# A change to a kernel

A Trainium2 kernel in raw Bass. Each change is traced through the code before it is run; then its result is given, and at the end why.

## The inputs

From the reference program:

~~~python
D_MODEL = 2048
BATCH = 1
SEQ = 256
DEPTH = 2
N_META = 16
N_A = DEPTH // 2
N_B = DEPTH - N_A
HG_KDIM = 128
HG_HEADS = D_MODEL // HG_KDIM
HG_FDIM = HG_HEADS * HG_KDIM
HG_VDIM = D_MODEL // HG_HEADS
CHUNK = 64
FOX_HEADS = 16
FOX_HDIM = D_MODEL // FOX_HEADS
Q_BLOCK = 128
EPS = 1e-6
MASK_VALUE = -1e30
DEPTH_2 = 1
D_MIX = D_MODEL
CONV_CH = D_MIX // 2
HEAD_DIM = 64
N_Q_HEADS = (D_MIX - CONV_CH) // HEAD_DIM
N_KV_HEADS = 2
GQA_GROUP = N_Q_HEADS // N_KV_HEADS
ATTN_CH = N_Q_HEADS * HEAD_DIM
KV_CH = N_KV_HEADS * HEAD_DIM
IN_COLS = 2 * CONV_CH + ATTN_CH + 2 * KV_CH
CONV_K = 31
WINDOW = 128
BLOCK = 128
ROT_DIM = HEAD_DIM // 4
ROPE_THETA = 500000.0
N_KEYS = 128
N_EXPERTS = N_KEYS * N_KEYS
PEER_HEADS = 8
PEER_KEY_DIM = 256
PEER_HALF = PEER_KEY_DIM // 2
PEER_TOPK = 16
PEER_CHUNK = 128
_drawn_inputs = setup_inputs
def setup_inputs(seed=0):
    out = dict(first_inputs(seed))
    for name, value in second_inputs(seed + 1).items():
        if name != "x":
            out[name + "_2"] = value
    return out
def setup_inputs(seed=0):
    import zlib
    import numpy as np
    out = dict(_drawn_inputs(seed))
    spreads = {}
    factors = {'gamma_lb': 3.989,
     'a_out_norm': 2.921,
     'kv_norm': 5.494,
     'fox_b_f': 3.08,
     'fox_k_norm': 7.097,
     'b_norm': 5.394,
     'b_q_norm': 7.122,
     'norm1_g_2': 9.299,
     'conv_ln_g_2': 28.96,
     'conv_ln_b_2': 30.04,
     'q_norm_g_2': 31.841,
     'k_norm_g_2': 32.836,
     'attn_sinks_2': 57.656,
     'norm2_g_2': 21.488,
     'b_in_2': 8.0,
     'conv_dw_b_2': 8.0}
    for name, (base, spread) in spreads.items():
        noise = np.random.default_rng([zlib.crc32(name.encode()), seed]).standard_normal(out[name].shape)
        drawn = base * np.exp(spread * noise) if base else spread * noise
        out[name] = __import__('jax').numpy.asarray(drawn.astype(out[name].dtype))
    for name, factor in factors.items():
        out[name] = (out[name] * factor).astype(out[name].dtype)
    return out
~~~

## The kernel

This version passes the check below. Parts that the changes do not touch are left out, as marked.

~~~python
from contextlib import ExitStack
import numpy as np
import concourse.bass as bass
from concourse import mybir
ALU = mybir.AluOpType
ACT = mybir.ActivationFunctionType
F32 = mybir.dt.float32
F32R = mybir.dt.float32r
BF16 = mybir.dt.bfloat16
U32 = mybir.dt.uint32
I32 = mybir.dt.int32
AX_X = mybir.AxisListType.X
P = 128
D = 2048
KT = D // P
META = 16
SEQ = 256
L = META + SEQ
# ... lines 19 to 21 left out
CH = 64
NCH = SEQ // CH
MID = CH // 2 - 1
CONV_T = 8
# ... lines 26 to 31 left out
T_HGRN = 0
T_AOUT = T_HGRN + 4 * HEADS
T_KV = T_AOUT + KT
T_FORGET = T_KV + 2 * HEADS
T_QZ = T_FORGET + 1
T_BOUT = T_QZ + 2 * HEADS
T_CONV = T_BOUT + KT
T_SWK = T_CONV + 2 * CONV_T
T_SWV = T_SWK + 1
T_SWQ = T_SWV + 1
T_WOUT = T_SWQ + 8
# ... lines 43 to 49 stand in the diff
N_UP = (SEG - EARLY, SEG)
UP_AT = (EARLY, 0)
UP_BEFORE = (0, SEG - EARLY)
T_U = [TILES, TILES + N_UP[0] + SEG]
# ... lines 54 to 59 stand in the diff
                  ("k_norm", HEADS), ("b_norm", KT), ("q_norm", HEADS), ("norm1", KT), ("b_in", 26),
                  ("conv_w", CONV_T * TAPS), ("conv_b", CONV_T), ("ln_g", CONV_T), ("ln_b", CONV_T),
                  ("swq_g", 1), ("swk_g", 1), ("norm2", KT), ("b_f", 1), ("sinks", 16)):
# ... lines 63 to 65 left out
CONSTS = {}
# ... lines 67 to 77 left out
def constants():
    c = np.zeros((P, N_CONSTS), np.float32)
    def put(name, a):
        at, n = CONSTS[name]
# ... lines 82 to 88 left out
    for base in (0, HD):
# ... lines 90 to 122 left out
def static(v):
    return isinstance(v, int)
def need(eng, sem, value):
    if not static(value) or value > 0:
        eng.wait_ge(sem, value)
def within(i, n):
    return not static(i) or 0 <= i < n
class Chain:
    def __init__(self, eng, sem):
        self.eng, self.sem, self.base, self.n = eng, sem, 0, 0
# ... lines 133 to 136 left out
    def run(self, body, full, count, tail):
        for i in range(full + 1):
            before = self.n
            body(i)
        per = self.n - before
        total = self.base + self.n
        with self.eng.Fori(full + 1, count) as i:
            self.base, self.n = total + (i - (full + 1)) * per, 0
            body(i)
            assert self.n == per
        self.base, self.n = total + (count - full - 1) * per, 0
        for i in range(count, count + tail):
            body(i)
class Named:
    pass
class Tile:
    def __init__(self, base, i, s, turn=4):
# ... lines 154 to 163 stand in the diff
        return t
def build(nc, hT_in, params_in, consts_in, masks_in, pos_in, keys_in, w_in, u_in, v_in, out):
    with ExitStack() as ctx:
        def sem(name):
            return ctx.enter_context(nc.semaphore(name))
        def tensor(stack, name, shape, dt=F32, **kw):
            return stack.enter_context(nc.sbuf_tensor(name, shape, dt, **kw))
        params = tensor(ctx, "params", [P, N_PARAMS])
        consts = tensor(ctx, "consts", [P, N_CONSTS])
        rinv = tensor(ctx, "rinv", [P, L])
# ... lines 174 to 188 left out
        hT = tensor(ctx, "hT", [P, KT, L])
        with ExitStack() as st:
# ... lines 191 to 198 stand in the diff
        with ExitStack() as st:
            (g.qr, g.fr, g.vr, g.zr, g.qs, g.fg, g.kk, g.zs, g.sq_q, g.sq_f, g.sq_z, g.logf, g.cum, g.dmid, g.dlast,
             g.e_mid, g.e_nmid, g.e_cum, g.e_last, g.qi, g.ki, g.qe, g.ks, g.osq, g.lnv, g.rn, g.on, g.mm) = (
                tensor(st, "g_" + name, [P, L]) for name in ("qr", "fr", "vr", "zr", "qs", "fg", "kk", "zs", "sq_q",
                                                             "sq_f", "sq_z", "logf", "cum", "dmid", "dlast", "e_mid",
                                                             "e_nmid", "e_cum", "e_last", "qi", "ki", "qe", "ks",
                                                             "osq", "lnv", "rn", "on", "mm"))
# ... lines 206 to 265 left out
        e.gates = tensor(ctx, "e_gates", [P, 3, SEQ, 2], BF16)
        e.iota = tensor(ctx, "e_iota", [P, SUBKEYS], BF16)
        SPREAD_BYTES = STEP * (SUBKEYS + 4 * SEG)
        with ExitStack() as st:
            e.row = tensor(st, "e_row", [P, 2, STEP, SUBKEYS], BF16)
# ... lines 271 to 285 stand in the diff
            r.keys = tensor(st, "r_keys", [P, 2 * PEER_HEADS, P])
            r.qT = tensor(st, "r_qT", [P, SEQ])
# ... lines 288 to 299 left out
        def par(name, j=0, n=1, rows=P):
            at = PARAMS[name][0]
            return params[0:rows, bass.ds(at + j, n)]
        def con(name, rows=P):
            at, n = CONSTS[name]
# ... lines 305 to 315 left out
        def at3(t, j, cols=slice(None)):
            return t[:, bass.ds(j, 1), cols]
        def one3(ap):
            return ap.rearrange("p (a n) -> p a n", a=1)
# ... lines 320 to 322 left out
        w_lo_done = [sem("w_lo_done0"), sem("w_lo_done1")]
        halves_done = sem("halves_done")
        evacuated = sem("evacuated")
        x_hi_done = sem("x_hi_done")
        x_split = sem("x_split")
# ... lines 328 to 337 left out
        cols_all, cols_q = slice(0, L), slice(META, L)
        block = ctx.enter_context(nc.Block())
        def split_hi(act, t):
            act.wait_ge(w_loaded[t.q], 16 * t.m + 16)
            for half in range(2):
                need(act, halves_done, 2 * t.n + half - 3 if not static(t.n) or t.n not in RESUMED else 2 * T_CONV)
                act.activation(whi[:, (2 * t.q + half) % 4, :], raw[:, t.q, half * 1024:(half + 1) * 1024],
                               ACT.Copy).then_inc(w_hi_done, 1)
        def split_lo(eng, t, half):
            eng.wait_ge(w_hi_done, 2 * t.k + half + 1)
            slot, at = (2 * t.q + half) % 4, slice(half * 1024, (half + 1) * 1024)
            eng.tensor_tensor(wlo[:, t.q, at], raw[:, t.q, at], whi[:, slot, :].bitcast(F32),
                              ALU.subtract).then_inc(w_lo_done[half], 1)
        def project(te, t, x, cols, skipped=0, ps=None):
# ... lines 352 to 354 left out
            for half in range(2):
                te.wait_ge(w_lo_done[half], t.k + 1)
                if static(t.n) and t.n in FIRST:
                    te.wait_ge(x_split, SPLITS[t.n] - (8 if half == 0 else 0))
                slot = (2 * t.q + half) % 4
                for k in range(8):
                    kk = half * 8 + k
                    hi, lo = whi[:, slot, k * P:(k + 1) * P], wlo[:, t.q, kk * P:(kk + 1) * P]
                    te.matmul(ps, hi, x[0][:, kk, cols], start=(kk == 0), stop=False)
# ... lines 364 to 370 stand in the diff
            ps = bank[t.q % 2][:, 0:n]
            for kk in range(KT):
                last = te.matmul(ps, raw[:, t.q, kk * P:(kk + 1) * P], x[:, kk, 0:n], start=(kk == 0),
                                 stop=(kk == KT - 1))
                if kk % 8 == 7:
                    last.then_inc(halves_done, 1)
        def landed(eng, t):
            eng.wait_ge(halves_done, 2 * t.n + 2)
        def proj_ps(t, n):
            return bank[t.q % 2][:, 0:n]
        SUM = bank[2]
        def out_steps(base, i, s):
# ... lines 383 to 415 stand in the diff
            def body(i):
                for s in range(4):
                    j, t = out_steps(base, i, s)
                    if splits_next(base, j):
                        split_hi(act, t.next())
                    if within(j - 1, KT):
                        act.wait_ge(evacuated, t.n)
# ... lines 423 to 426 left out
                        else:
                            act.activation(at3(y[0], j - 1, slice(0, n)), at3(hT, j - 1, cols), ACT.Copy,
                                           scale=par(gain, j - 1)).then_inc(x_hi_done, 1)
# ... lines 430 to 441 left out
        def out_vector(ve, ch, spec, halves):
            base, _, cols, gain, y, nroot = spec
            n = cols.stop - cols.start
            def body(i):
                for s in range(4):
                    j, t = out_steps(base, i, s)
                    if within(j - 1, KT):
# ... lines 449 to 455 stand in the diff
                        ve.wait_ge(x_hi_done, SPLITS[base] + j)
                        ve.scalar_tensor_tensor(at3(y[1], j - 1, slice(0, n)), at3(hT, j - 1, cols),
                                                par(gain, j - 1), at3(y[0], j - 1, slice(0, n)).bitcast(F32),
                                                ALU.mult, ALU.subtract).then_inc(x_split, 1)
                    if within(j - 1, KT):
# ... lines 461 to 465 left out
                            ins = ve.tensor_tensor(root[:, 0:n], root[:, 0:n], sq2[:, (s - 1) % 2, 0:n], ALU.add)
# ... lines 467 to 474 stand in the diff
        ROOT_AFTER = {T_AOUT: 2, T_BOUT: 3, T_WOUT: 4}
        def out_pool(po, ch, spec, halves):
            base = spec[0]
            def body(i):
                for s in range(4):
# ... lines 480 to 490 stand in the diff
        fg_done = sem("fg_done")
# ... lines 492 to 519 left out
        def hgrn_tensor(te, ch):
# ... lines 521 to 528 left out
            def body(h):
# ... lines 530 to 544 left out
                if within(p, HEADS):
# ... lines 546 to 551 left out
                    for c_ in range(NCH + 1):
                        cs, rows, _ = span(c_)
# ... lines 554 to 579 left out
                if within(p, HEADS):
                    te.wait_ge(states_done, h)
                    for c_ in range(1, NCH + 1):
                        cs, _, _ = span(c_)
# ... lines 584 to 648 left out
        def hgrn_vector(ve, ch):
# ... lines 650 to 671 left out
            def body(h):
# ... lines 673 to 727 left out
                if within(p, HEADS):
                    ve.wait_ge(ds_done, h)
                    ch.link(ve.tensor_copy(g.state[:, 0, :], B_DS[:, 0:P]))
                    for c_ in range(1, NCH):
                        end = META + CH * c_ - 1
# ... lines 733 to 741 left out
            def body(h):
                for s in range(4):
                    split_lo(po, Tile(T_HGRN, h, s).next(), 1)
# ... lines 745 to 752 left out
            def body(i):
                for u in range(2):
                    h = 2 * i + u
                    if within(h, HEADS):
                        project(te, Tile(T_KV, i, 2 * u), xa, cols_all)
                        project(te, Tile(T_KV, i, 2 * u + 1), xa, cols_all)
                        te.wait_ge(ksq_done, h + 1)
                        need(te, krn_done, h)
                        if static(h) and h == 0:
                            te.wait_ge(root_done, 2)
                        te.matmul(SUM[:, 0:L], con("ones"), f.ksq[:], start=True, stop=True).then_inc(ksum_done, 1)
# ... lines 764 to 839 left out
            def body(i):
                for s in range(4):
                    split_lo(po, Tile(T_KV, i, s).next(), 1)
# ... lines 843 to 1018 left out
            def body(i):
                for s in range(4):
                    t = Tile(T_CONV, i, s)
                    if static(t.n) and t.n == T_CONV:
                        te.wait_ge(xn1_done, KT)
                    project_fp32(te, t, xn1, SEQ)
            ch.run(body, 0, CONV_T // 2, 0)
        def conv_scalar(act, ch):
            def body(i):
                for u in range(2):
                    j = 2 * i + u
                    if within(j - 1, CONV_T):
                        act.wait_ge(evacuated, Tile(T_CONV, i, 2 * u).n)
                        need(act, hconv_done, j - 1)
                        act.activation(c.sg[:], c.gr[:], ACT.Sigmoid, bias=par("b_in", CONV_T + j - 1))\
                            .then_inc(csig_done, 1)
                    if within(j - 1, CONV_T):
                        side_products(act, j)
# ... lines 1037 to 1104 left out
            def body(i):
                for s in range(4):
                    if s % 2 and within(2 * i + s // 2 - 1, CONV_T):
                        side_sum(po, 2 * i + s // 2)
            ch.run(body, 1, CONV_T // 2, 0)
        NQ = 8
        NSLOT = 2 + NQ
        S = Named()
# ... lines 1113 to 1119 left out
        B_RO, B_SA, B_SB, B_TA, B_TB = bank[3], bank[4], bank[5], bank[6], bank[7]
        B_SCS, B_TR = (B_SA, B_SB), (B_TA, B_TB)
        half_p = (slice(0, HD), slice(HD, P))
        def swa_tensor(te, ch):
            for s in range(NSLOT + 6):
# ... lines 1125 to 1165 left out
                if 0 <= j < NQ:
# ... lines 1167 to 1171 left out
                    te.matmul(B_RO[:, 0:SEQ], c.mask[:, MASK_S:MASK_S + P], c.qn[:], start=True, stop=True).then_inc(S.q_rot, 1)
# ... lines 1173 to 1183 left out
                if 0 <= j < NQ:
# ... lines 1185 to 1189 left out
                            last = te.transpose(B_TR[hh][:, n * P:(n + 1) * P], c.pr[hh][:, n * P:(n + 1) * P],
                                                con("ident"))
# ... lines 1192 to 1197 stand in the diff
                    act.activation(c.sg[:], c.gr[:], ACT.Sigmoid, bias=par("b_in", 2 * CONV_T - 1))\
                        .then_inc(csig_done, 1)
                    side_products(act, CONV_T)
                    act.wait_ge(S.table, 1)
                    act.activation(c.sin[:], c.t1[:], ACT.Sin)
                    act.activation(c.cos[:], c.mm[:], ACT.Sin).then_inc(S.table, 1)
                if s == 1:
                    act.wait_ge(evacuated, T_SWK + 1)
                    act.activation(c.k1[:], c.kr[:], ACT.Identity, bias=par("b_in", 24))
                    act.activation(c.ksq[:], c.kr[:], ACT.Square, bias=par("b_in", 24)).then_inc(S.k_bias, 1)
                if s == 2:
                    act.wait_ge(evacuated, T_SWK + 2)
# ... lines 1210 to 1213 left out
                if s == 3:
                    act.wait_ge(S.mean, 1)
                    act.activation(c.mu[:], B_TB[:, 0:SEQ], ACT.Copy, scale=1.0 / (CONV_T * P)).then_inc(S.mu, 1)
# ... lines 1217 to 1224 left out
                if s == 5:
                    act.wait_ge(S.var, CONV_T)
# ... lines 1227 to 1232 stand in the diff
                    need(act, S.o, j)
                    for hh in range(2):
                        last = act.activation(c.pt[hh][:], B_TR[hh][:, 0:3 * P].rearrange("p (a b) -> p a b", a=3),
                                              ACT.Copy)
# ... lines 1237 to 1243 left out
                if 0 <= j < NQ:
                    act.wait_ge(evacuated, T_SWQ + j + 1)
# ... lines 1246 to 1249 left out
                if s - 1 in CONV_SLOTS:
                    act.wait_ge(S.soft, CONV_SLOTS.index(s - 1) + 1)
                    act.activation(c.csig[:], c.gr[:], ACT.Exp, scale=-1.0).then_inc(S.csig, 1)
# ... lines 1253 to 1261 left out
                if s in CONV_SLOTS:
                    k = CONV_SLOTS.index(s)
# ... lines 1264 to 1271 stand in the diff
                    tp = Tile(T_CONV, 0, 2 * CONV_T - 1)
                    landed(ve, tp)
                    ve.wait_ge(csig_done, CONV_T - 1)
                    ve.tensor_tensor(c.gr[:], proj_ps(tp, SEQ), rinv[:, 0:SEQ], ALU.mult).then_inc(evacuated, 1)
# ... lines 1276 to 1286 left out
                    ve.tensor_scalar(c.mm[:], c.t1[:], 0.5, None, ALU.mult).then_inc(S.table, 1)
                    conv_steps(ve, ch, CONV_T // 2, 0, True)
                if s == 1:
                    landed(ve, Tile(T_SWK, 0, 0))
                    ve.tensor_tensor(c.kr[:], proj_ps(Tile(T_SWK, 0, 0), SEQ), rinv[:, 0:SEQ], ALU.mult)\
                        .then_inc(evacuated, 1)
# ... lines 1293 to 1296 left out
                if s == 2:
                    landed(ve, Tile(T_SWV, 0, 0))
                    ve.tensor_tensor(c.vr[:], proj_ps(Tile(T_SWV, 0, 0), SEQ), rinv[:, 0:SEQ], ALU.mult)\
                        .then_inc(evacuated, 1)
# ... lines 1301 to 1305 left out
                if 0 <= j < NQ:
                    tq = Tile(T_SWQ, 0, j)
# ... lines 1308 to 1313 stand in the diff
                    ve.scalar_tensor_tensor(c.gr[:], c.cys[k % 2], -1.0, c.ar[:], ALU.mult, ALU.max)\
                        .then_inc(S.soft, 1)
                if s in CONV_SLOTS:
                    k = CONV_SLOTS.index(s)
# ... lines 1318 to 1321 left out
                    ve.tensor_scalar(c.ct[:], c.cys[k % 2], -40.0, None, ALU.max).then_inc(S.ct, 1)
# ... lines 1323 to 1333 left out
                if s == 3:
# ... lines 1335 to 1337 left out
                    ve.tensor_tensor(c.cv[:], c.cv[:], one3(c.mu[:]).broadcast_to([P, CONV_T, SEQ]),
                                     ALU.subtract).then_inc(S.cen, 1)
# ... lines 1340 to 1346 stand in the diff
                    need(ve, S.tr, j)
                    for hh in range(2):
# ... lines 1349 to 1370 left out
                                                None, ALU.mult)
                    last.then_inc(S.pr, 1)
# ... lines 1373 to 1379 stand in the diff
            ve.tensor_tensor(dst[:], dst[:], c.t1[:], ALU.add).then_inc(done, 1)
        S.q_f_k = sem("s_k_f")
        c.csqs = [c.csq[:], c.acc[:]]
        c.cys = [c.cy[:], c.sg[:]]
# ... lines 1384 to 1389 stand in the diff
        (R.sub, R.top, R.soft) = (
            sem("r_" + name) for name in ("sub", "top", "soft"))
        B_SUB = (bank[3], bank[4])
        R_BANKS = (0, 1, 5, 6)
# ... lines 1394 to 1403 left out
        def route_tensor(te, ch):
            te.wait_ge(rinv_done, 3)
            te.wait_ge(evacuated, T_PEERQ)
            def body(i):
                for s in range(TURN):
                    t, p = route_tile(i, s), s % HEAD
                    project(te, t, xb, slice(0, SEQ), skipped=2, ps=route_ps(t.q))
                    if p - 1 in KEY_AT:
                        w = KEY_AT.index(p - 1)
                        j = 2 * head_of(i, s) + w
                        te.wait_ge(evacuated, t.n)
                        need(te, R.top, j - 1)
                        for n in range(2):
                            last = te.matmul(one3(B_SUB[w][:, n * P:(n + 1) * P]),
                                             r.qT[:, n * P:(n + 1) * P], at3(r.keys, j), start=True, stop=True)
                        last.then_inc(R.sub, 1)
            ch.run(body, 0, 4, 0)
        def keep(act, t, h, p):
            u = 4 * h + UP_KEPT[p]
            act.wait_ge(evacuated, t.n + 1)
            lone(act)
            act.activation(at3(e.coef, u), one3(e.hid[:, UP_KEPT[p] % 2, :]), ACT.Gelu).then_inc(kept, 1)
        def route_scalar(act, ch):
            def body(i):
                for s in range(TURN):
                    split_hi(act, route_tile(i, s).next())
                    if s and (s - 1) % HEAD in UP_KEPT:
                        keep(act, route_tile(i, s - 1), head_of(i, s - 1), (s - 1) % HEAD)
                    if s == 0 and (not static(i) or i):
                        keep(act, route_tile(i - 1, TURN - 1), head_of(i - 1, TURN - 1), HEAD - 1)
# ... lines 1434 to 1440 left out
        def route_vector(ve, ch):
# ... lines 1442 to 1472 left out
            def evacuate(t, h, p):
# ... lines 1474 to 1480 left out
                ve.tensor_tensor(dst, route_ps(t.q), rinv[:, 0:SEQ], ALU.mult).then_inc(evacuated, 1)
# ... lines 1482 to 1486 left out
            def body(i):
                for s in range(TURN):
# ... lines 1489 to 1504 left out
                        sub_top(h, 1)
# ... lines 1506 to 1512 stand in the diff
            positions()
            split_lo(ve, Tile(T_U[0], 0, 1).next(), 0)
            gather(PEER_HEADS - 1, 0)
            split_lo(ve, Tile(T_U[0], 0, 2).next(), 0)
# ... lines 1517 to 1532 left out
        def top8(ve, ch, src, val, idx, tile=None):
# ... lines 1534 to 1551 left out
            def body(i):
                for s in range(TURN):
                    split_lo(po, route_tile(i, s).next(), 1)
# ... lines 1555 to 1557 left out
        spread, spread_in = sem("spread"), sem("spread_in")
        gelu_done, coef_done = sem("gelu_done"), sem("coef_done")
        coef_hi_done, coef_split = sem("coef_hi_done"), sem("coef_split")
        flushed, stored = sem("flushed"), sem("stored")
        STEPS = SEQ // STEP
# ... lines 1563 to 1570 left out
        def slots_scalar(act, ch):
            act.wait_ge(slots_tr, 1)
            for w in range(2):
                act.activation(e.slots[:, w, :, :],
# ... lines 1575 to 1598 stand in the diff
            need(te, spread_in, at - 1)
            if g_ and q < 2:
                te.wait_ge(flushed, 8 * (g_ - 1) + FLUSHED_AT[3 + b] + 1)
# ... lines 1602 to 1605 left out
            last.then_inc(spread, 1)
        def up_project(te, t, ps):
            for half in range(2):
                te.wait_ge(w_lo_done[half], t.k + 1)
                slot = (2 * t.q + half) % 4
                for k in range(8):
                    kk = half * 8 + k
                    hi, lo = whi[:, slot, k * P:(k + 1) * P], wlo[:, t.q, kk * P:(kk + 1) * P]
                    te.matmul(ps, hi, xb[0][:, kk, 0:SEQ], start=(kk == 0), stop=False)
                    te.matmul(ps, hi, xb[1][:, kk, 0:SEQ], start=False, stop=False)
# ... lines 1616 to 1639 stand in the diff
            if g_ == 0:
                act.wait_ge(multiplied, q + 1)
            else:
                act.wait_ge(spread, q + g_ * STEPS + 1)
            act.activation(e.coef[:, first:SEG, q * STEP:(q + 1) * STEP],
                           S_BANKS[q % 2][:].rearrange("p (c e) -> p e c", c=STEP)[:, first:SEG, :], ACT.Copy)\
                .then_inc(spread_in, 1)
        def multiply_kept(ve, q):
            ve.wait_ge(spread, q + 1)
            if q == 0:
                ve.wait_ge(kept, EARLY)
# ... lines 1651 to 1672 stand in the diff
                    if within(j, N_UP[g_]):
                        split_hi(act, t.next())
                    act.wait_ge(evacuated, t.n - g_ * SEG)
                    need(act, coef_done, j - 2 + UP_BEFORE[g_])
                    act.activation(e.act[:, (s + 1) % 2, :], e.hid[:, (s + 1) % 2, :], ACT.Gelu)\
# ... lines 1678 to 1693 stand in the diff
                             ALU.is_equal)
            ve.wait_ge(one_set, at + 1)
            for w in range(3):
                last = ve.tensor_tensor(pairs(e.col[:, b, w, :, :]), pairs(e.one[:, b, :, :]),
                                        per_token(e.gates[:, w, now, :], SEG), ALU.mult)
            last.then_inc(cols_set, 1)
# ... lines 1700 to 1705 left out
        def gate_parts(ve, ch):
# ... lines 1707 to 1712 left out
            ch.link(ve.tensor_tensor(e.rest[:, 1, :], e.rest[:, 0, :], e.gates[:, 1, :, 0], ALU.subtract))
            ch.link(ve.tensor_copy(e.gates[:, 2, :, :], twice(e.rest[:, 1, :])))
        def both_lo(ve, t):
# ... lines 1716 to 1764 stand in the diff
                    ve.wait_ge(gelu_done, j + UP_BEFORE[g_])
                    k = UP_AT[g_] + j - 1
                    ve.tensor_tensor(at3(e.coef, k), one3(e.act[:, (s + 1) % 2, :]), at3(e.coef, k),
# ... lines 1768 to 1774 stand in the diff
            return not static(i) or t.n < TILES_ALL
        def down_tensor(te, ch, g_):
            te.wait_ge(evacuated, T_V[g_] - g_ * SEG)
# ... lines 1778 to 1780 left out
            def body(i):
                for s in range(4):
                    j, t = 4 * i + s, Tile(T_V[g_], i, s)
                    te.wait_ge(coef_split, j + 1 + g_ * SEG)
                    final = static(j) and j == SEG - 1
                    for half in range(2):
                        te.wait_ge(w_lo_done[half], t.k + 1)
# ... lines 1788 to 1796 left out
                        last.then_inc(halves_done, 1)
            ch.run(body, 0, SEG // 4 - 1, 1)
        def down_scalar(act, ch, g_):
            def coef_hi(j, b):
                act.activation(one3(e.coef_hi[:, b, :]), at3(e.coef, j), ACT.Copy).then_inc(coef_hi_done, 1)
            act.wait_ge(coef_done, UP_BEFORE[g_] + N_UP[g_])
            coef_hi(0, 0)
            def body(i):
                for s in range(4):
                    j, t = 4 * i + s, Tile(T_V[g_], i, s)
                    if within_all(t.next(), i):
                        split_hi(act, t.next())
                    if within(j + 1, SEG):
                        act.wait_ge(halves_done, 2 * t.n)
                        lone(act)
                        coef_hi(j + 1, (s + 1) % 2)
            ch.run(body, 0, SEG // 4 - 1, 1)
        def down_vector(ve, ch, g_):
            def coef_lo(j, b):
# ... lines 1816 to 1819 left out
            def body(i):
                for s in range(4):
                    j, t = 4 * i + s, Tile(T_V[g_], i, s)
                    if within_all(t.next(), i):
                        both_lo(ve, t.next())
                    if within(j + 1, SEG):
                        coef_lo(j + 1, (s + 1) % 2)
# ... lines 1827 to 1835 left out
        def _(sp):
# ... lines 1837 to 1874 left out
        def _(te):
# ... lines 1876 to 1891 left out
        def _(act):
# ... lines 1893 to 1904 left out
            act.wait_ge(S.m, NQ)
            act.wait_ge(S.cm, CONV_T)
# ... lines 1907 to 1913 left out
        def _(ve):
# ... lines 1915 to 1921 left out
            out_vector(ve, ch, OUT[1], (0,))
# ... lines 1923 to 1929 stand in the diff
                down_vector(ve, ch, g_)
            flush(ve, SEGS - 1)
        @block.gpsimd
        def _(po):
            ch = Chain(po, pool_chain)
            hgrn_pool(po, ch)
            out_pool(po, ch, OUT[0], (1,))
            kv_pool(po, ch)
            qz_pool(po, ch)
# ... lines 1939 to 1945 stand in the diff
def kernel(**inputs):
# ... lines 1947 to 1977 left out
    def put(name, v):
        at, n = PARAMS[name]
# ... lines 1980 to 2014 left out
~~~

## The check

Each version is built for the chip and then run in the instruction-level simulator with its race detector on. The run must end, and the outputs must be finite and agree with the reference within bounds. A version can fail by a data race, a semaphore race, a deadlock, NaN or inf, wrong values, a read of memory that it has not written, or a refusal by the build. The simulator fills memory that was never written with NaN and refuses most reads of bytes that still belong to an earlier tile.

## Change 1, to the kernel above

~~~diff
--- before.py
+++ after.py
@@ -43,7 +43,7 @@
 T_PEERQ = T_WOUT + KT
 EARLY = 32
 TILES = T_PEERQ + 2 * PEER_HEADS + EARLY
-NATIVE = T_PEERQ - T_CONV
+NATIVE = T_WOUT - T_CONV
 SUBKEYS = 128
 SEGS = 2
 SEG = SUBKEYS // SEGS
@@ -54,6 +54,7 @@
 T_V = [T_U[g] + N_UP[g] for g in range(SEGS)]
 TILES_ALL = T_V[1] + SEG
 STEP = 8
+N_ACT = 18
 PARAMS = {}
 _at = 0
 for _name, _n in (("a_norm", KT), ("gamma0", KT), ("gamma1", KT), ("a_out_norm", HEADS), ("kv_norm", KT),
@@ -154,10 +155,10 @@
         self.q = (base + s) % 4
         self.m = i * (turn // 4) + (base + s) // 4
         self.n = 4 * self.m + self.q
-        self.k = self.n - (NATIVE if base >= T_PEERQ else 0)
+        self.k = self.n - (NATIVE if base >= T_WOUT else 0)
     def next(self):
         t = Tile.__new__(Tile)
-        t.k = T_CONV if static(self.n) and self.n == T_PEERQ - 1 else self.k + 1
+        t.k = T_CONV if static(self.n) and self.n == T_WOUT - 1 else self.k + 1
         t.q = (self.q + 1) % 4
         t.m = self.m + (self.q == 3)
         t.n = self.n + 1
@@ -191,8 +192,6 @@
             xn1 = tensor(st, "xn1", [P, KT, SEQ])
         xb = (tensor(ctx, "xb_hi", [P, KT, L], F32R), tensor(ctx, "xb_lo", [P, KT, L], F32R))
         innermost = ExitStack()
-        with ExitStack() as st:
-            xn2 = tensor(st, "xn2", [P, KT, SEQ])
         xa = (tensor(innermost, "xa_hi", [P, KT, L], F32R), tensor(innermost, "xa_lo", [P, KT, L], F32R))
         bank = [ctx.enter_context(nc.psum_tensor(f"bank{i}", [P, 512], F32)) for i in range(8)]
         g = Named()
@@ -271,15 +270,15 @@
             e.one = tensor(st, "e_one", [P, 2, STEP, SEG], BF16)
             e.col = tensor(st, "e_col", [P, 2, 3, STEP, SEG], BF16)
             with ExitStack() as s2:
-                e.act = tensor(s2, "e_act", [P, 2, SEQ])
+                e.coef_lo = tensor(s2, "e_coef_lo", [P, 2, SEQ], F32R)
             with ExitStack() as s2:
-                e.coef_lo = tensor(s2, "e_coef_lo", [P, 2, SEQ], F32R)
+                e.act = tensor(s2, "e_act", [P, N_ACT, SEQ])
         with ExitStack() as st:
-            st.enter_context(nc.sbuf_tensor("e_skip", [P, SPREAD_BYTES + 2 * SEQ], F32))
+            st.enter_context(nc.sbuf_tensor("e_skip", [P, SPREAD_BYTES + N_ACT * SEQ], F32))
             e.coef = tensor(st, "e_coef", [P, SEG, SEQ])
         r = Named()
         with ExitStack() as st:
-            st.enter_context(nc.sbuf_tensor("r_skip", [P, SPREAD_BYTES + 2 * SEQ + EARLY * SEQ], F32))
+            st.enter_context(nc.sbuf_tensor("r_skip", [P, SPREAD_BYTES + N_ACT * SEQ + EARLY * SEQ], F32))
             e.e1 = tensor(st, "e_e1", [P, GROUPS, SLOTS])
             e.e2 = tensor(st, "e_e2", [P, GROUPS, SLOTS])
             e.gate = tensor(st, "e_gate", [P, GROUPS, SLOTS])
@@ -364,7 +363,7 @@
                     te.matmul(ps, hi, x[1][:, kk, cols], start=False, stop=False)
                     last = te.matmul(ps, lo, x[0][:, kk, cols], start=False, stop=(kk == KT - 1))
                 last.then_inc(halves_done, 1)
-        RESUMED = (T_PEERQ, T_PEERQ + 1)
+        RESUMED = (T_WOUT, T_WOUT + 1)
         def project_fp32(te, t, x, n):
             te.wait_ge(evacuated, t.n - 1)
             te.wait_ge(w_loaded[t.q], 16 * t.m + 16)
@@ -383,33 +382,25 @@
             j = 4 * i + s
             return j, Tile(base, i, s)
         OUT = ((T_AOUT, xb, cols_all, "kv_norm", xa, 1), (T_BOUT, xa, cols_q, "norm1", xn1, 3),
-               (T_WOUT, xn2, cols_q, "norm2", xb, 4))
-        SPLITS = {T_HGRN: 16, T_AOUT: 32, T_KV: 48, T_QZ: 64, T_BOUT: 80, T_WOUT: 80, T_PEERQ: 96}
+               (T_WOUT, xa, cols_q, "norm2", xb, 4))
+        SPLITS = {T_HGRN: 16, T_AOUT: 32, T_KV: 48, T_QZ: 64, T_BOUT: 80, T_WOUT: 96, T_PEERQ: 112}
         FIRST = (T_AOUT, T_KV, T_QZ, T_BOUT, T_PEERQ)
         SQ_BEFORE = {T_AOUT: 4, T_BOUT: 4 + 16, T_WOUT: 4 + 32}
         def out_tensor(te, ch, spec):
             base, x, cols, _, _, _ = spec
             n = cols.stop - cols.start
-            if base == T_WOUT:
-                te.wait_ge(S.cm, CONV_T)
-                te.wait_ge(S.m, NQ)
+            if base not in FIRST:
+                te.wait_ge(x_split, SPLITS[base])
             def body(i):
                 for s in range(4):
-                    if base == T_WOUT:
-                        project_fp32(te, Tile(base, i, s), x, n)
-                    else:
-                        project(te, Tile(base, i, s), x, slice(0, n))
+                    project(te, Tile(base, i, s), x, slice(0, n))
             ch.run(body, 0, KT // 4, 0)
             te.wait_ge(sq_added, ADDED_BEFORE[base] + KT)
             te.wait_ge(root_done, {T_AOUT: 1, T_BOUT: 2, T_WOUT: 3}[base])
             te.matmul(SUM[:, 0:n], con("ones"), root[:, 0:n], start=True, stop=True).then_inc(sum_done, 1)
         xn1_done = sem("xn1_done")
         def splits_next(base, j):
-            if base == T_AOUT:
-                return within(j, KT)
-            if base == T_BOUT:
-                return within(j, KT - 1)
-            return static(j) and j == KT - 1
+            return within(j, KT - 1 if base == T_BOUT else KT)
         def out_scalar(act, ch, spec):
             base, _, cols, gain, y, _ = spec
             n = cols.stop - cols.start
@@ -449,7 +440,7 @@
                         ve.wait_ge(halves_done, 2 * t.n)
                         ve.tensor_tensor(at3(hT, j - 1, cols), one3(bank[(t.q + 3) % 4 % 2][:, 0:n]),
                                          at3(hT, j - 1, cols), ALU.add).then_inc(evacuated, 1)
-                    if base != T_WOUT and splits_next(base, j):
+                    if splits_next(base, j):
                         for half in halves:
                             split_lo(ve, t.next(), half)
                     if within(j - 1, KT) and base != T_BOUT:
@@ -467,8 +458,7 @@
                         ins.then_inc(sq_added, 1)
                     if static(j) and j == KT:
                         break
-            if base != T_WOUT:
-                ve.wait_ge(w_lo_done[0], base + 1)
+            ve.wait_ge(w_lo_done[0], base + 1 if base < T_WOUT else T_CONV + 1)
             ch.run(body, 1, 3, 2)
             ve.wait_ge(root_done, ROOT_AFTER[base])
             ve.reciprocal(rinv[:, 0:n], root[:, 0:n]).then_inc(rinv_done, 1)
@@ -480,11 +470,7 @@
                     if splits_next(base, 4 * i + s):
                         for half in halves:
                             split_lo(po, Tile(base, i, s).next(), half)
-            if base == T_WOUT:
-                po.wait_ge(w_lo_done[0], T_CONV)
-                body(KT // 4 - 1)
-            else:
-                ch.run(body, 0, 3, 1)
+            ch.run(body, 0, 3, 1)
         zeros_l = zt[:]
         masks_f, masks_c, masks_r = sem("masks_f"), sem("masks_c"), sem("masks_r")
         gates_done = sem("gates_done")
@@ -1192,6 +1178,8 @@
                     last.then_inc(S.tr, 1)
         def swa_scalar(act, ch):
             for s in range(NSLOT + 6):
+                if s == NSLOT - 1:
+                    split_hi(act, Tile(T_SWK, 0, s).next())
                 if s == 0:
                     act.wait_ge(evacuated, T_SWK)
                     act.wait_ge(hconv_done, CONV_T - 1)
@@ -1227,6 +1215,10 @@
                     ch.link(act.activation(c.lnv[:], B_TA[:, 0:SEQ], ACT.Ln, bias=con("eps"),
                                            scale=1.0 / (CONV_T * P)))
                     act.activation(c.rstd[:], c.lnv[:], ACT.Exp, scale=-0.5).then_inc(S.rstd, 1)
+                if s - 2 in CONV_SLOTS:
+                    k = CONV_SLOTS.index(s - 2)
+                    act.wait_ge(S.cm, k + 1)
+                    act.activation(xa[0][:, k, 0:SEQ], c.cm[:], ACT.Copy).then_inc(x_hi_done, 1)
                 j = s - 7
                 if 0 <= j < NQ:
                     act.wait_ge(S.tr, j + 1)
@@ -1264,8 +1256,18 @@
                     act.wait_ge(S.ct, k + 1)
                     ch.link(act.activation(c.kr[:], c.ct[:], ACT.Exp, scale=-1.0))
                     act.activation(c.ar[:], c.kr[:], ACT.Ln, bias=con("one")).then_inc(S.cy, 1)
+                j = s - 8
+                if 0 <= j < NQ:
+                    act.wait_ge(S.m, j + 1)
+                    act.activation(xa[0][:, CONV_T + j, 0:SEQ], c.mm[:], ACT.Copy).then_inc(x_hi_done, 1)
         CONV_SLOTS = [6 + k for k in range(CONV_T)]
         def swa_vector(ve, ch):
+            xcount = [0]
+            def lo_part(tile_k, src):
+                xcount[0] += 1
+                ve.wait_ge(x_hi_done, SPLITS[T_BOUT] + xcount[0])
+                ve.tensor_tensor(xa[1][:, tile_k, 0:SEQ], src, xa[0][:, tile_k, 0:SEQ].bitcast(F32),
+                                 ALU.subtract).then_inc(x_split, 1)
             for s in range(NSLOT + 6):
                 t = Tile(T_SWK, 0, s)
                 if s == 0:
@@ -1308,6 +1310,8 @@
                     landed(ve, tq)
                     need(ve, S.q_bias, j)
                     ve.tensor_tensor(c.qr[:], proj_ps(tq, SEQ), rinv[:, 0:SEQ], ALU.mult).then_inc(evacuated, 1)
+                if s - 2 in CONV_SLOTS:
+                    lo_part(CONV_SLOTS.index(s - 2), c.cm[:])
                 if s - 1 in CONV_SLOTS:
                     k = CONV_SLOTS.index(s - 1)
                     ve.wait_ge(S.cy, k + 1)
@@ -1340,7 +1344,8 @@
                 j = s - 8
                 if 0 <= j < NQ:
                     ve.wait_ge(S.o, j + 1)
-                    ve.tensor_copy(xn2[:, CONV_T + j, :], B_RO[:, SEQ:2 * SEQ]).then_inc(S.m, 1)
+                    ve.wait_ge(x_split, SPLITS[T_BOUT] + xcount[0])
+                    ve.tensor_copy(c.mm[:], B_RO[:, SEQ:2 * SEQ]).then_inc(S.m, 1)
                 j = s - 6
                 if 0 <= j < NQ:
                     ve.wait_ge(S.sc, j + 1)
@@ -1373,7 +1378,11 @@
                 if s - 1 in CONV_SLOTS:
                     k = CONV_SLOTS.index(s - 1)
                     ve.wait_ge(S.csig, k + 1)
-                    ve.tensor_tensor(xn2[:, k, :], c.cys[k % 2], c.csig[:], ALU.mult).then_inc(S.cm, 1)
+                    need(ve, x_split, SPLITS[T_BOUT] + xcount[0])
+                    ve.tensor_tensor(c.cm[:], c.cys[k % 2], c.csig[:], ALU.mult).then_inc(S.cm, 1)
+                j = s - 8
+                if 0 <= j < NQ:
+                    lo_part(CONV_T + j, c.mm[:])
         def rotary(ve, ch, src, dst, done):
             ve.tensor_tensor(dst[:], src[:], c.cos[:], ALU.mult)
             ch.link(ve.tensor_tensor(c.t1[:], B_RO[:, 0:SEQ], c.sin[:], ALU.mult))
@@ -1384,6 +1393,9 @@
         S.soft, S.csig = sem("s_soft"), sem("s_csig")
         def swa_pool(po, ch):
             for s in range(NSLOT):
+                if s == NSLOT - 1:
+                    for half in range(2):
+                        split_lo(po, Tile(T_SWK, 0, s).next(), half)
                 if s == 0:
                     side_sum(po, CONV_T)
         R = Named()
@@ -1506,7 +1518,7 @@
                     if p == 5:
                         candidates()
             ve.tensor_copy(e.iota[:], con("iota"))
-            ve.wait_ge(w_lo_done[0], T_CONV + 1)
+            ve.wait_ge(w_lo_done[0], T_PEERQ + 1 - NATIVE)
             ch.run(body, 1, 4, 0)
             split_lo(ve, Tile(T_U[0], 0, 0).next(), 0)
             evacuate(Tile(T_U[0] - 1, 0, 0), PEER_HEADS - 1, HEAD - 1)
@@ -1575,24 +1587,41 @@
                                bank[3][:, w * SEQ:(w + 1) * SEQ].rearrange("p (a b) -> p a b", b=1)
                                .broadcast_to([P, SEQ, 2]), ACT.Copy)
             act.activation(e.slot_gate, bank[4][:, 0:SEQ], ACT.Copy).then_inc(slots_in, 1)
-        AHEAD = 12
         S_BANKS = (bank[3], bank[4])
-        UP_BANKS = (2, 7, 5, 6, 0, 1)
-        FLUSHED_AT = {b: n for n, b in enumerate((2, 3, 4, 7, 5, 6, 0, 1))}
-        def up_bank(j):
-            return UP_BANKS[j // 2] if j < AHEAD else UP_BANKS[j % 4]
-        def up_ps(j):
-            half = j % 2 if j < AHEAD else 0
-            return bank[up_bank(j)][:, half * SEQ:(half + 1) * SEQ]
+        U_BANKS = R_BANKS
+        FIRST_UP = T_U[1] % 4
+        FLUSHED_AT = {b: n for n, b in enumerate((U_BANKS[FIRST_UP], 3, U_BANKS[(FIRST_UP + 1) % 4], 4,
+                                                  U_BANKS[(FIRST_UP + 2) % 4], U_BANKS[(FIRST_UP + 3) % 4], 2, 7))}
+        STATIC_UP = 32
+        def up_ps(q):
+            return bank[U_BANKS[q % 4]][:, 0:SEQ]
         UP_FIRST = (3, 0)
-        STEPS_A_TILE = 4
         def steps_of(g_, j):
             k = j - UP_FIRST[g_]
-            return range(k * STEPS_A_TILE, (k + 1) * STEPS_A_TILE) if 0 <= k < STEPS // STEPS_A_TILE else ()
-        def late_of(g_, j):
-            start = UP_FIRST[g_] + STEPS // STEPS_A_TILE
-            done = lambda i: 0 if i < start else min(4 * (i - start + 1), i)
-            return range(done(j - 1), done(j))
+            upto = lambda k: min((8 * k + 4) // 5, STEPS)
+            return range(upto(k), upto(k + 1)) if k >= 0 else ()
+        def up_plan(g_):
+            last = max(j for j in range(STATIC_UP) if steps_of(g_, j))
+            end = STATIC_UP if N_UP[g_] == STATIC_UP else STATIC_UP - 1
+            plan, hid, act, gated = [], 0, 0, 0
+            for j in range(end + 1):
+                gates = range(gated, min(gated + 5, act) if last < j < end else act if j == end else gated)
+                gated = gates.stop
+                hids, acts = [], []
+                while act < hid and (act < N_ACT or act - N_ACT < gated):
+                    acts.append(act)
+                    act += 1
+                while j >= UP_FIRST[g_] and hid < j and (hid < N_ACT + 2 or hid - N_ACT - 2 < gated) and hid - 2 < act:
+                    hids.append(hid)
+                    hid += 1
+                    while act < hid and (act < N_ACT or act - N_ACT < gated):
+                        acts.append(act)
+                        act += 1
+                rest = range(gated, j if j == end else gated)
+                gated = rest.stop
+                plan.append((gates, hids, acts, rest))
+            assert hid == act == gated == end
+            return plan
         def spread_step(te, g_, q):
             b, at = q % 2, q + g_ * STEPS
             te.wait_ge(cols_set, at + 1)
@@ -1616,24 +1645,23 @@
                     last = te.matmul(ps, lo, xb[0][:, kk, 0:SEQ], start=False, stop=(kk == KT - 1))
                 last.then_inc(halves_done, 1)
         def up_tensor(te, ch, g_):
-            for j in range(16):
+            for j in range(STATIC_UP):
                 if j == UP_FIRST[0] and g_ == 0:
                     slots_tensor(te, ch)
                 t = Tile(T_U[g_], j // 4, j % 4)
-                if j >= AHEAD:
-                    te.wait_ge(evacuated, T_U[g_] - g_ * SEG + 2 * (j - AHEAD + 1))
-                elif g_:
-                    te.wait_ge(flushed, 8 * (g_ - 1) + FLUSHED_AT[up_bank(j)] + 1)
-                elif up_bank(j) in R_BANKS:
-                    te.wait_ge(evacuated, T_U[0])
-                up_project(te, t, up_ps(j))
+                if g_ and j < 4:
+                    te.wait_ge(flushed, 8 * (g_ - 1) + FLUSHED_AT[U_BANKS[t.q]] + 1)
+                else:
+                    te.wait_ge(evacuated, t.n - g_ * SEG - 3)
+                up_project(te, t, up_ps(t.q))
                 for q in steps_of(g_, j):
                     spread_step(te, g_, q)
-            with te.Fori(4, N_UP[g_] // 4) as i:
-                for s in range(4):
-                    t = Tile(T_U[g_], i, s)
-                    te.wait_ge(evacuated, t.n - g_ * SEG - 3)
-                    up_project(te, t, up_ps(AHEAD + s))
+            if N_UP[g_] > STATIC_UP:
+                with te.Fori(STATIC_UP // 4, N_UP[g_] // 4) as i:
+                    for s in range(4):
+                        t = Tile(T_U[g_], i, s)
+                        te.wait_ge(evacuated, t.n - g_ * SEG - 3)
+                        up_project(te, t, up_ps(t.q))
         multiplied = sem("multiplied")
         def spread_in_of(act, g_, q):
             first = EARLY if g_ == 0 else 0
@@ -1651,22 +1679,24 @@
             now = e.coef[:, 0:EARLY, q * STEP:(q + 1) * STEP]
             ve.tensor_tensor(now, S_BANKS[q % 2][:].rearrange("p (c e) -> p e c", c=STEP)[:, 0:EARLY, :], now,
                              ALU.mult).then_inc(multiplied, 1)
-        def gelu(act, g_, j, b):
+        def gelu(act, g_, j):
             act.wait_ge(evacuated, T_U[g_] - g_ * SEG + j + 1)
-            need(act, coef_done, j - 1 + UP_BEFORE[g_])
-            act.activation(e.act[:, b, :], e.hid[:, b, :], ACT.Gelu).then_inc(gelu_done, 1)
+            need(act, coef_done, (j - N_ACT + 1 if j >= N_ACT else 0) + UP_BEFORE[g_])
+            act.activation(e.act[:, j % N_ACT, :], e.hid[:, j % 2, :], ACT.Gelu).then_inc(gelu_done, 1)
         def up_scalar(act, ch, g_):
-            for j in range(16):
+            for j, (_, _, acts, _) in enumerate(up_plan(g_)):
                 if j == UP_FIRST[0] and g_ == 0:
                     slots_scalar(act, ch)
-                if g_ or j >= UP_FIRST[0]:
+                if j < STATIC_UP and (g_ or j >= UP_FIRST[0]):
                     split_hi(act, Tile(T_U[g_], j // 4, j % 4).next())
                 if j == 0 and g_:
                     act.wait_ge(coef_split, SEG * g_)
+                for k in acts:
+                    gelu(act, g_, k)
                 for q in steps_of(g_, j):
                     spread_in_of(act, g_, q)
-                for k in late_of(g_, j):
-                    gelu(act, g_, k, k % 2)
+            if N_UP[g_] == STATIC_UP:
+                return
             def body(i):
                 for s in range(4):
                     j, t = 4 * i + s, Tile(T_U[g_], i, s)
@@ -1678,16 +1708,13 @@
                         .then_inc(gelu_done, 1)
                     if static(j) and j == N_UP[g_]:
                         break
-            with act.Fori(4, N_UP[g_] // 4) as i:
+            with act.Fori(STATIC_UP // 4, N_UP[g_] // 4) as i:
                 body(i)
             body(N_UP[g_] // 4)
         def operands(ve, g_, q):
             b, at = q % 2, q + g_ * STEPS
             now = slice(q * STEP, (q + 1) * STEP)
-            if g_ == 0 and q >= 2:
-                multiply_kept(ve, q - 2)
-            else:
-                need(ve, spread, at - 1)
+            need(ve, spread, at - 1)
             ve.tensor_tensor(pairs(e.one[:, b, :, :]), keys(g_ * SEG, SEG), per_token(e.slots[:, 1, now, :], SEG),
                              ALU.is_equal).then_inc(one_set, 1)
             ve.tensor_tensor(pairs(e.row[:, b, :, :]), keys(0, SUBKEYS), per_token(e.slots[:, 0, now, :], SUBKEYS),
@@ -1716,49 +1743,53 @@
             for half in range(2):
                 split_lo(ve, t, half)
         def hidden(ve, g_, j):
-            ve.wait_ge(halves_done, 2 * (T_U[g_] + (j | 1 if j < AHEAD else j) + 1))
+            t = Tile(T_U[g_], j // 4, j % 4)
+            landed(ve, t)
             need(ve, gelu_done, j - 1 + UP_BEFORE[g_])
-            ve.tensor_tensor(e.hid[:, j % 2, :], up_ps(j), rinv[:, 0:SEQ],
-                             ALU.mult).then_inc(evacuated, 1)
+            ve.tensor_tensor(e.hid[:, j % 2, :], up_ps(t.q), rinv[:, 0:SEQ], ALU.mult).then_inc(evacuated, 1)
         def gated(ve, g_, j):
             ve.wait_ge(gelu_done, j + 1 + UP_BEFORE[g_])
             k = UP_AT[g_] + j
-            ve.tensor_tensor(at3(e.coef, k), one3(e.act[:, j % 2, :]), at3(e.coef, k), ALU.mult)\
+            ve.tensor_tensor(at3(e.coef, k), one3(e.act[:, j % N_ACT, :]), at3(e.coef, k), ALU.mult)\
                 .then_inc(coef_done, 1)
         def up_vector(ve, ch, g_):
             if g_ == 0:
                 gate_parts(ve, ch)
                 ve.wait_ge(w_lo_done[1], T_U[0] + UP_FIRST[0] + 1 - NATIVE)
             else:
-                for q in steps_of(g_, 0)[:2]:
+                for q in steps_of(g_, 0):
                     operands(ve, g_, q)
                 flush(ve, g_ - 1)
-            for j in range(16):
-                steps, late = steps_of(g_, j), late_of(g_, j)
-                for q in steps[:2]:
-                    if q >= 2 or g_ == 0:
+            last = max(j for j in range(STATIC_UP) if steps_of(g_, j))
+            for j, (gates, hids, _, rest) in enumerate(up_plan(g_)):
+                steps = steps_of(g_, j)
+                if g_ == 0:
+                    for q in steps_of(g_, j - 1):
+                        multiply_kept(ve, q)
+                if j or g_ == 0:
+                    for q in steps[:1]:
                         operands(ve, g_, q)
-                if g_ == 0 and late and late[0] == 0:
-                    multiply_kept(ve, STEPS - 2)
-                    multiply_kept(ve, STEPS - 1)
-                if g_ or j >= UP_FIRST[0]:
+                if j < STATIC_UP and (g_ or j >= UP_FIRST[0]):
                     both_lo(ve, Tile(T_U[g_], j // 4, j % 4).next())
-                for q in steps[2:]:
-                    operands(ve, g_, q)
-                for n, k in enumerate(late):
-                    if n == 0:
-                        ve.wait_ge(spread_in, STEPS * (g_ + 1))
+                if j == last + 1:
+                    ve.wait_ge(spread_in, STEPS * (g_ + 1))
+                for k in gates:
+                    gated(ve, g_, k)
+                for k in hids:
                     hidden(ve, g_, k)
-                    if n:
-                        gated(ve, g_, k - 1)
-                if late:
-                    gated(ve, g_, late[-1])
+                if j or g_ == 0:
+                    for q in steps[1:]:
+                        operands(ve, g_, q)
+                for k in rest:
+                    gated(ve, g_, k)
+            if N_UP[g_] == STATIC_UP:
+                return
             def body(i):
                 for s in range(4):
                     j, t = 4 * i + s, Tile(T_U[g_], i, s)
                     ve.wait_ge(halves_done, 2 * t.n)
                     need(ve, gelu_done, j - 2 + UP_BEFORE[g_])
-                    ve.tensor_tensor(e.hid[:, (s + 1) % 2, :], up_ps(AHEAD + (s + 3) % 4), rinv[:, 0:SEQ],
+                    ve.tensor_tensor(e.hid[:, (s + 1) % 2, :], up_ps(t.q + 3), rinv[:, 0:SEQ],
                                      ALU.mult).then_inc(evacuated, 1)
                     if within(j, N_UP[g_]):
                         both_lo(ve, t.next())
@@ -1768,7 +1799,7 @@
                                      ALU.mult).then_inc(coef_done, 1)
                     if static(j) and j == N_UP[g_]:
                         break
-            with ve.Fori(4, N_UP[g_] // 4) as i:
+            with ve.Fori(STATIC_UP // 4, N_UP[g_] // 4) as i:
                 body(i)
             body(N_UP[g_] // 4)
         def within_all(t, i):
@@ -1923,7 +1954,7 @@
             conv_vector(ve, ch)
             ve.wait_ge(masks_c, 32)
             swa_vector(ve, ch)
-            out_vector(ve, ch, OUT[2], ())
+            out_vector(ve, ch, OUT[2], (0,))
             route_vector(ve, ch)
             for g_ in range(SEGS):
                 up_vector(ve, ch, g_)
@@ -1939,7 +1970,7 @@
             out_pool(po, ch, OUT[1], (1,))
             conv_pool(po, ch)
             swa_pool(po, ch)
-            out_pool(po, ch, OUT[2], (0, 1))
+            out_pool(po, ch, OUT[2], (1,))
             route_pool(po, ch)
             for j in range(UP_FIRST[0]):
                 split_lo(po, Tile(T_U[0], j // 4, j % 4).next(), 1)
~~~

### Trace

1. Hunks in order.
- NATIVE becomes T_WOUT-T_CONV, and `Tile.k` and `next()` rebase at T_WOUT. N_ACT=18.
- xn2 goes; xa takes the mixer output.
- e.act becomes [P,18,SEQ]; the e_skip and r_skip offsets grow.
- RESUMED, OUT[2], SPLITS, `out_tensor`, `splits_next`, and the w_lo_done waits and halves of `out_vector`/`out_pool` change.
- The swa functions gain hi/lo splits through c.cm, c.mm, x_hi_done and x_split, plus the split of the first WOUT tile.
- `route_vector` waits on a new count.
- The up phase gets U_BANKS, FLUSHED_AT, a new `steps_of`, `up_plan`, 32 static tiles, and reordered multiply_kept/hidden/gelu/gated.

2. Tile numbers: CONV 161, SWK 177, SWQ 179, WOUT 187, PEERQ 203, T_U[0]=251, T_V[0]=283, T_U[1]=347, T_V[1]=411. NATIVE=26. `Tile(T_SWK,0,9)` has n=186; its next has n=187, q=3, k=161. `Tile(T_WOUT,0,0).next()` has n=188, k=162. PEERQ has k=177. The sequence is contiguous.

3. Does the first WOUT split count correctly? Scalar splits at s=9. Pool's `split_lo` waits for w_hi_done 323 and 324; tiles 0..160 gave 322. Pool raises both w_lo_done to 162. `out_vector` waits for T_CONV+1=162 before its own increments, so pool and vector increments of w_lo_done[0] are ordered. The last WOUT iteration (j=15) splits 203, giving 178, and `route_vector` waits for 203+1-26=178. The counts agree.

4. whi reuse: RESUMED (187, 188) waits for halves_done 2*T_CONV=322, the end of tile 160, the last user of the ring. Tile 189 waits for 2*189-3=375, when tile 187's first half is done. That closes it.

5. x_split totals: 80 before, 16 added in swa, 16 in WOUT. `te.wait_ge(x_split, 96)` precedes WOUT, and its split waits for x_hi_done 96+j. PEERQ waits for 104/112. Each lo_part has waited for its hi part, so 96 covers both halves of xa.

6. Order in swa: slots s=8..15 run conv k=s-8 and then mixer j=s-8 on both scalar and vector, so x_hi_done 80+xcount names the right write. cm k is written in vector slot k+7 and read in slot k+8. The next write to c.cm is behind the wait on x_split, and that lo part waited for scalar's read. c.mm is treated the same way before each `tensor_copy`. Both are also read-after-write on VectorE, which the Trainium skill's VectorE page says needs more than the DRAIN: lo_part waits for x_hi_done, which scalar raises only after S.cm or S.m. Closed.

7. Can the slots deadlock? Scalar's last wait in slot s is S.m j+1. Vector reaches that copy after waiting on S.cy (scalar slot s-1) and on S.o, whose pt comes from scalar slot s-1. Scalar's csig precedes its S.m wait. `split_hi` at s=9 needs raw slot 3, last used by tile 183 in te slot 6. No printed cycle.

8. Where do c.cm and the c buffers live? The lines naming them are left out. xa as a live buffer from slot 8 is 34816 B against xn2's 16384; the overlays are unseen.

9. Space: e.act adds 16*256*4=16384 B. Row, one and col take 12288 B = 3072 words = SPREAD_BYTES, so e_skip (3072+4608 words) puts e.coef exactly after e.act. r_skip leaves the first 32 coef rows free for `keep`. The limit cannot be formed, since raw, whi, wlo and the unseen buffers decide it.

10. `steps_of`: upto gives 0,2,4,5,7,8,... and upto(20)=32, so 32 steps over 20 tiles. Last j is 22 for g0 and 19 for g1. Calls with j-1<UP_FIRST return ().

11. `up_plan(0)`, end 32: j=3 gives hids 0,1,2 and acts 0,1,2. By j=20 hid=20 and act=18. j=21,22 stall. At j=23 gates 0..4, then acts 18 and 19, then hids and acts 20,21,22. At j=32 gate 30, hid 31, act 31, rest 31. The assertion holds. For g1, end 31, gates start at j=20; j=31 finishes with hid=act=gated=31.

12. Does the stall starve TensorE? Tile j needs tile j-4 evacuated. Tile 23 needs hid 19, done at vector j=20. Tile 24 needs hid 20, done at vector j=23, whose `spread_in` wait for 32 depends on step 31 at te j=22 and on multiply_kept(31) at the top of j=23. It moves.

13. Scalar blocks at j in `spread_in_of` on multiplied, which vector raises at j+1. At j=3 scalar issues split_hi and gelu 0..2 first. Vector j=3 needs only those; operands q=1 need spread 0. Vector j=4 multiplies steps 0,1 (te j=3), releasing scalar before both_lo needs split_hi of j=4. Te step 2 waits for spread_in 1, released too. No cycle.

14. Buffers: hidden k waits for gelu_done k-1, freeing hid[k%2]. gelu k waits for coef_done k-17, meaning gated k-18 is finished, which frees act[k%18]. UP_BEFORE[1]=32 matches g0's increments.

15. Dynamic g1 tail: j=32 handles tile 31, q=(347+31)%4=2; `up_ps(t.q + 3)` is up_ps(6), index 2. Scalar writes e.act slot 1, last used by gelu 19, gated earlier; the pending gated 30 uses slot 12. Te's Fori(8,16) waits match. `body(16)` breaks. For g0 the return is right, since j=31 already splits T_V[0]'s first tile.

16. Flush: first tiles of g1 use banks 6,0,1,5, with FLUSHED_AT 0,2,4,5; banks 3,4 are 1,3. The body of `flush` is left out, and whether it walks this dict is unseen. Banks 2 and 7 are next used in down, after evacuated counts that follow flush on VectorE. Te's up banks (0,1,5,6) are disjoint from spread banks 3,4, so up tiles and spread steps do not meet in the PSUM page's bank collision; each ring bank is behind evacuated, or behind flushed for the first four tiles of g1.

17. e.act over e.coef_lo: gelu 0 of g1 waits for evacuation of tile 347, whose matmuls complete after down's (the skill's TensorE page: MATMULs complete in program order). Down's coef_lo writes are ordered after gated's reads on VectorE through ScalarE: gated raises `coef_done`, `down_scalar` waits for all of it before `coef_hi`, and coef_lo waits for `coef_hi_done`.

18. Weighing: no printed line yields a fault. The riskiest access is vector's rewrite of c.mm/c.cm, closed by the wait on x_split. Remaining risk is the 16 KiB of growth and the unseen overlays; the forecast is a pass.

Verdict before the run: it passes the check (chance of passing: 77 in 100).

### Result

The version passed the check. It also gave the right result on a Trainium2 chip.

## Why change 1 passed

A near version deadlocked:

~~~text
DeadlockException: Deadlock detected!
simulate(): machine quiescent with 8 timeline(s) still parked — deadlock:
  Core 0: ACT waits for DVE, DVE waits for ACT.
  The program has branches, so an instruction said to be still to come may never run.
  Core 0: ACT is stuck at I-14719 (Activation, kernel.py:1672): multiplied (Sem228) is 1 and must be >= 2. DVE I-19098 (TensorTensor, kernel.py:1680) would add 1, but comes 4 instructions after I-19091, where DVE is stuck; 30 more instructions would add to it.
[cut]
~~~

From that version to this one:

~~~diff
--- before.py
+++ after.py
@@ -1715,8 +1715,5 @@
             b, at = q % 2, q + g_ * STEPS
             now = slice(q * STEP, (q + 1) * STEP)
-            if g_ == 0 and q >= 2:
-                multiply_kept(ve, q - 2)
-            else:
-                need(ve, spread, at - 1)
+            need(ve, spread, at - 1)
             ve.tensor_tensor(pairs(e.one[:, b, :, :]), keys(g_ * SEG, SEG), per_token(e.slots[:, 1, now, :], SEG),
                              ALU.is_equal).then_inc(one_set, 1)
@@ -1767,11 +1764,10 @@
             for j, (gates, hids, _, rest) in enumerate(up_plan(g_)):
                 steps = steps_of(g_, j)
+                if g_ == 0:
+                    for q in steps_of(g_, j - 1):
+                        multiply_kept(ve, q)
                 if j or g_ == 0:
                     for q in steps[:1]:
                         operands(ve, g_, q)
-                if j == last + 1:
-                    if g_ == 0:
-                        multiply_kept(ve, STEPS - 2)
-                        multiply_kept(ve, STEPS - 1)
                 if j < STATIC_UP and (g_ or j >= UP_FIRST[0]):
                     both_lo(ve, Tile(T_U[g_], j // 4, j % 4).next())
~~~

The tightest place is the handshake between ScalarE and VectorE in the first up group. In slot 3 ScalarE runs `spread_in_of` for steps 0 and 1, and step 1 waits for `multiplied` 2. Its next `split_hi`, in slot 4, is queued behind that. VectorE's `both_lo` in slot 4 needs that `split_hi`, because `split_lo` waits on `w_hi_done`.

Here `for q in steps_of(g_, j - 1): multiply_kept(ve, q)` stands at the top of VectorE's slot 4, before `both_lo`. Both multiplications are therefore issued first, and ScalarE is released.

The near version did them inside `operands`, two steps late. In slot 4, `operands` 2 multiplied step 0 and then came `both_lo`; step 1 waited for `operands` 3, after `both_lo` and `hidden`. The message fits: `multiplied` is 1 and must be >= 2, I-19098 would add 1, and 30 more would add after it (1 + 1 + 30 = 32 steps). It does not say what I-19091 is; likely it is the first `split_lo` of that `both_lo`.

The deciding rule comes from the code and the message: each engine passes its waits in program order. The near version on a chip: not run.

The trace in hindsight. The forecast was right. Step 13 decided it: it runs slots 3 and 4 and finds both multiplications "before both_lo needs split_hi of j=4". Step 12 checks the far end, with `multiply_kept` of step 31 at the top of slot 23.

Step 18 names the rewrite of `c.mm` and `c.cm` as the riskiest access; the near run shows that the order in step 13 was at least as delicate.

Steps 7, 8, 9 and 16 rest partly on left-out lines: TensorE's mixer slots, the homes of the `c` buffers, the space total, the body of `flush` and the banks of the down phase. The pass settles those doubts for the simulator and its build; the correct chip run is separate evidence that this version works there.

To carry over. When work that raises a semaphore is moved between software-pipelined slots, run the first slots on both engines and check that each increment the other engine waits for is issued before any wait on something queued behind that engine's wait.
